# A change to a kernel

A Trainium2 kernel in raw Bass. Each change is traced through the code before it is run; then its result is given, and at the end why.

## The inputs

From the reference program:

~~~python
D_MODEL = 1024
BATCH = 1
SEQ = 1024
DEPTH = 1
GRID_W = 64
CTX_LEN = 256
MLA_HEADS = 8
QK_NOPE = 64
QK_ROPE = 32
V_HEAD = 64
Q_LORA = 384
KV_LORA = 256
Q_BLOCK = 128
ROPE_THETA = 10000.0
MLA_SCALE = (QK_NOPE + QK_ROPE) ** -0.5
M_HEADS = 4
M_DQK = 64
M_DV = 128
CHUNK = 128
N_EXPERTS = 32
TOP_K = 4
D_FF = 1024
SWIGLU_LIMIT = 7.0
SWIGLU_ALPHA = 1.702
MOE_BLOCK = 128
EPS = 1e-6
MLA_WIDTH = MLA_HEADS * V_HEAD
MLSTM_WIDTH = M_HEADS * M_DV
MIX_WIDTH = MLA_WIDTH + MLSTM_WIDTH
IN_SPLITS = (Q_LORA, KV_LORA, QK_ROPE, M_HEADS * M_DQK, M_HEADS * M_DQK, MLSTM_WIDTH, MLSTM_WIDTH, 4 * M_HEADS)
IN_WIDTH = sum(IN_SPLITS)
kernel_name = "hybrid_mla_mlstm_moe_dit_block"
_drawn_inputs = setup_inputs
def setup_inputs(seed: int = 0) -> dict:
    key = jax.random.key(seed)
    ks = jax.random.split(key, 24)
    L, D = DEPTH, D_MODEL
    nrm = lambda k, shape, scale: jax.random.normal(k, shape, jnp.float32) * scale
    gain = lambda k, shape: 1.0 + nrm(k, shape, 0.05)
    b_gates = (nrm(ks[9], (L, 4, M_HEADS), 0.3) + jnp.array([0.0, 3.0, 0.0, 3.0], jnp.float32)[None, :, None]).reshape(L, 4 * M_HEADS)
    return {
        "x": nrm(ks[0], (BATCH, SEQ, D), 1.0),
        "c": nrm(ks[1], (BATCH, D), 1.0),
        "ctx": nrm(ks[2], (BATCH, CTX_LEN, D), 1.0),
        "c_ctx": nrm(ks[3], (D,), 1.0),
        "w_mod": nrm(ks[4], (L, D, 6 * D), D ** -0.5),
        "b_mod": nrm(ks[5], (L, 6 * D), 0.01),
        "norm1_g": gain(ks[6], (L, D)),
        "w_in": nrm(ks[7], (L, D, IN_WIDTH), D ** -0.5),
        "b_gates": b_gates,
        "q_norm_g": gain(ks[8], (L, Q_LORA)),
        "w_uq": nrm(ks[10], (L, Q_LORA, MLA_HEADS * (QK_NOPE + QK_ROPE)), Q_LORA ** -0.5),
        "kv_norm_g": gain(ks[11], (L, KV_LORA)),
        "w_ukv": nrm(ks[12], (L, KV_LORA, MLA_HEADS * (QK_NOPE + V_HEAD)), KV_LORA ** -0.5),
        "m_norm_g": gain(ks[13], (L, MLSTM_WIDTH)),
        "w_out": nrm(ks[14], (L, MIX_WIDTH, D), MIX_WIDTH ** -0.5),
        "norm2_g": gain(ks[15], (L, D)),
        "router_w": nrm(ks[16], (L, D, N_EXPERTS), D ** -0.5),
        "router_b": nrm(ks[17], (L, N_EXPERTS), 0.01),
        "w_gu": nrm(ks[18], (L, N_EXPERTS, D, 2 * D_FF), D ** -0.5),
        "b_gu": nrm(ks[19], (L, N_EXPERTS, 2 * D_FF), 0.01),
        "w_down": nrm(ks[20], (L, N_EXPERTS, D_FF, D), D_FF ** -0.5),
        "b_down": nrm(ks[21], (L, N_EXPERTS, D), 0.01),
        "final_norm_g": gain(ks[22], (D,)),
    }
def setup_inputs(seed=0):
    import zlib
    import numpy as np
    out = dict(_drawn_inputs(seed))
    spreads = {}
    factors = {'q_norm_g': 6.347, 'router_b': 3.201, 'b_gu': 8.0, 'b_down': 8.0}
    for name, (base, spread) in spreads.items():
        noise = np.random.default_rng([zlib.crc32(name.encode()), seed]).standard_normal(out[name].shape)
        drawn = base * np.exp(spread * noise) if base else spread * noise
        out[name] = __import__('jax').numpy.asarray(drawn.astype(out[name].dtype))
    for name, factor in factors.items():
        out[name] = (out[name] * factor).astype(out[name].dtype)
    return out
~~~

## The kernel

This version passes the check below. Parts that the changes do not touch are left out, as marked.

~~~python
from collections import namedtuple
from contextlib import contextmanager
import numpy as np
import concourse.bass as bass
from concourse import mybir
F32 = mybir.dt.float32
F32R = mybir.dt.float32r
BF16 = mybir.dt.bfloat16
I32 = mybir.dt.int32
U32 = mybir.dt.uint32
ALU = mybir.AluOpType
ACT = mybir.ActivationFunctionType
AX = mybir.AxisListType
P = 128
D = 1024
KD = D // P
SEQ = 1024
CTX = 256
TX = SEQ // P
TC = CTX // P
NT = TC + TX
KEYS = SEQ + CTX
EPS = 1e-6
QL, KVL, NOPE, ROPE, VH, HEADS = 384, 256, 64, 32, 64, 8
MH, MQK, MV = 4, 64, 128
# ... lines 26 to 66 left out
def phase_modulation(nc, a, m, PS):
    WIDE = 2 * D
    with semaphores(nc, "modulation") as sem:
# ... lines 70 to 89 left out
        with nc.Block() as block:
# ... lines 91 to 105 left out
            def _(pool):
                pool.memset(m.csilu[:, :, :], 0.0)
                pool.memset(m.ident[:, :], 0.0).then_inc(s_id, 1)
# ... lines 109 to 139 left out
            def _(pe):
                pe.wait_ge(s_id, 2)
                pe.wait_ge(s_rows, 32)
                pe.transpose(PS[:, 2, 0:16], crow[:, :], m.ident[0:16, 0:16]).then_inc(s_ct, 1)
                pe.wait_ge(s_v, 6 * 16)
                pe.transpose(PS[:, 3, 0:N_COLS], vrows[:, :], m.ident[0:N_COLS, 0:N_COLS]).then_inc(s_vt, 1)
# ... lines 146 to 162 left out
            def _(act):
# ... lines 164 to 170 left out
                act.dma_start(m.bgates[:, :], a["b_gates"].to_broadcast([P, 16])).then_inc(s_ld, 16)
# ... lines 172 to 178 left out
                act.activation(st[:, 3:4], st[:, 0:1], ACT.Ln, bias=m.eps[:, 0:1], scale=1.0 / D).then_inc(s_st, 1)
                act.wait_ge(s_st, 2)
                act.activation(st[:, 4:5], st[:, 3:4], ACT.Exp, scale=-0.5).then_inc(s_st, 1)
def phase_projection(nc, a, m, PS):
# ... lines 183 to 185 left out
    with semaphores(nc, "projection") as sem:
# ... lines 187 to 197 left out
        s_q, s_lat, s_o = sem("cq_done"), sem("ckv_done"), sem("o_gate_done")
# ... lines 199 to 263 left out
        def spread(sp, x):
            i, d = TC + (x - 1) // 2, (x - 1) % 2
            t, b = ORDER[d][i], x % 4
            sp.dma_start(m.rowm[b].rearrange("p h n -> p (h n)"), a["rowm"][t:t + 1, d, :].to_broadcast([P, MH * P])).then_inc(m.s_bc[b], 16)
            for e in range(2):
                sp.dma_start(m.roww[b][64 * e:64 * e + 64, :, :].rearrange("p c n -> p (c n)"),
                             a["roww"][t:t + 1, d, e, :].to_broadcast([64, 2 * P])).then_inc(m.s_bc[b], 16)
        m.spread, m.ORDER = spread, ORDER
        with nc.Block() as block:
            @block.gpsimd
            def _(pool):
                pool.memset(bm[:, :, :], 0.0).then_inc(s_bz, 1)
                pool.wait_ge(s_o, TX)
# ... lines 277 to 293 left out
                for n, t, d in CTX:
# ... lines 295 to 297 left out
                    pool.tensor_tensor(m.kw[d][:, :, :], m.mk[:, t, :].rearrange("p (h n) -> p h n", h=MH),
                                       w.to_broadcast([P, MH, MQK]), ALU.mult).then_inc(s_kw, 1)
            @block.sync
            def _(sp):
# ... lines 302 to 333 left out
                for d in range(2):
                    dst = a["rowm"][:, d, :].rearrange("t (h n) -> h t n", n=P)
                    sp.dma_start(dst, rm[32 * d:32 * d + MH, :].rearrange("h (t n) -> h t n", n=P)).then_inc(s_rows, 16)
                    for e in range(2):
                        dst = a["roww"][:, d, e, :].rearrange("t (c n) -> c t n", n=P)
                        sp.dma_start(dst, rwi[32 * d + e:32 * d + MH:2, :].rearrange("c (t n) -> c t n", n=P)).then_inc(s_rows, 16)
# ... lines 340 to 343 left out
            def _(act):
# ... lines 345 to 367 left out
                def sweep_hi(u):
# ... lines 369 to 372 left out
                    else:
                        act.wait_ge(s_o, u - 1)
# ... lines 375 to 411 left out
                for u in range(TX):
# ... lines 413 to 416 left out
                    act.wait_ge(s_o, u + 1)
                    act.activation(m.og[:, u, :], PS[:, u % 2, :], ACT.Copy).then_inc(s_eo, 1)
                for t in range(NT):
# ... lines 420 to 430 left out
                    if t == 1:
                        act.wait_ge(s_fa, 1)
                        chain.done(act.activation(gln[:, :, :], gab[:, :, :], ACT.Exp, scale=-1.0))
                        act.activation(gln[:, :, :], gln[:, :, :], ACT.Ln, bias=1.0).then_inc(s_fl, 1)
# ... lines 435 to 445 left out
            def _(dve):
# ... lines 447 to 516 left out
                def last(r, d, t):
# ... lines 518 to 538 left out
                def gate_rows():
                    dve.wait_ge(s_gT, 1)
                    rows = PS[:, G0:G0 + 3, :].rearrange("p b n -> p (b n)")
# ... lines 542 to 549 left out
                def maxima(lo, hi):
                    for i in range(lo, hi):
                        for d in range(2):
                            t, p0 = ORDER[d][i], DIRS[d][0]
                            ins = dve.tensor_tensor_scan(chunk(rm, d, t), chunk(ra, d, t), chunk(ra, d, t),
                                                         mprev[p0:p0 + MH, t:t + 1], ALU.max, ALU.max)
                        gd.done(ins)
                        for d in range(2):
                            t, p0 = ORDER[d][i], DIRS[d][0]
                            nxt = ORDER[d][i + 1] if i + 1 < NT else NT
                            ins = dve.tensor_tensor(mprev[p0:p0 + MH, nxt:nxt + 1], last(rb, d, t), last(rm, d, t), ALU.add)
                        gd.done(ins)
                def exponents():
                    mp = mprev[:, 0:NT].rearrange("p (t o) -> p t o", o=1)
                    dve.tensor_tensor(c3(rwi), c3(rm), mp.to_broadcast([ROWS, NT, P]), ALU.subtract).then_inc(s_ex, 1)
# ... lines 565 to 641 left out
            def _(pe):
# ... lines 643 to 651 left out
                def split_group(bank, n, high, low, wh, wl, signal, lows_ready, first=False):
                    for k in range(KD):
                        if first:
# ... lines 655 to 662 left out
                for t in range(NT):
# ... lines 664 to 669 left out
                    split_group(2, 512, xh[t % 2], xl, lambda k: wKVh[:, k, :], lambda k: wKVl[:, k, :], s_kv, (s_xl, t + 1), first=(t == 0))
# ... lines 671 to 694 left out
                for u in range(TX):
# ... lines 696 to 698 left out
                    split_group(u % 2, 512, sxh[u % 2], sxl[u % 2], lambda k: wOh[:, k, :], lambda k: wOl[:, k, :], s_o, (s_sl, u + 1))
                pe.wait_ge(s_wB, 16 * KD)
                rows = PS[:, G0:G0 + 3, :].rearrange("p b n -> p (b n)")
                def gate_transposes():
# ... lines 703 to 705 left out
                    for t in range(NT):
                        tr = pe.transpose(rows[:, t * P:(t + 1) * P], gg[:, t, :], m.ident[:, :])
                    tr.then_inc(s_gT, 1)
                def column_transposes(pair, tiles):
# ... lines 710 to 713 left out
                    for q, r in enumerate(tiles):
                        for t in range(NT):
                            x = q * NT + t
                            tr = pe.transpose(rows[:, x * ROWS:(x + 1) * ROWS], r[:, t * P:(t + 1) * P], m.ident[0:ROWS, 0:ROWS])
# ... lines 718 to 736 left out
                for t in range(NT):
# ... lines 738 to 752 left out
                    if u >= 0:
                        for k in range(QK_):
                            pe.transpose(T[:, k * P:(k + 1) * P], cqn[:, k * P:(k + 1) * P], m.ident[:, :])
                    for k in range(KVK):
                        pe.transpose(T[:, (4 + k) * P:(5 + k) * P], ckvn[:, k * P:(k + 1) * P], m.ident[:, :])
                    if u >= 0:
                        pe.transpose(T[:, QL:QL + P], m.mk[:, t, 0:P], m.ident[:, :])
                        pe.transpose(T[:, 7 * P:8 * P], m.mk[:, t, P:2 * P], m.ident[:, :])
                    pe.transpose(T[0:ROPE, 6 * P:7 * P], krn[:, :], m.ident[:, :]).then_inc(s_cT, 1)
# ... lines 762 to 768 left out
def phase_mlstm(nc, a, m, PS):
# ... lines 770 to 772 left out
    with semaphores(nc, "mlstm") as sem:
# ... lines 774 to 787 left out
        wv = m.at("wv", [P, KVL // P, HEADS, VH], F32, m.W + 36864)
        m.early = m.early + [wv]
        uq = a["w_uq"].rearrange("l (k p) (h n) -> p (l k) h n", p=P, n=NOPE + ROPE)
        ukv = a["w_ukv"].rearrange("l (k p) (h n) -> p (l k) h n", p=P, n=NOPE + VH)
        EARLY = [(wq0[:, :, 0:NOPE + ROPE], uq[:, :, 0, :]), (wk0[:, :, :], ukv[:, :, 0, 0:NOPE]),
# ... lines 793 to 804 left out
        with nc.Block() as block:
            @block.sync
            def _(sp):
                for x, i, d in STEPS[4:]:
# ... lines 809 to 811 left out
                    if x - 5 < len(EARLY):
                        dst, src = EARLY[x - 5]
                        sp.dma_start(dst, src).then_inc(s_pre, 16)
                sp.wait_ge(s_pre, 16 * len(EARLY))
            @block.gpsimd
            def _(pool):
                for x, i, d in STEPS:
# ... lines 819 to 828 left out
                    pool.tensor_tensor(kw[d][:, :, :], m.mk[:, t, :].rearrange("p (h n) -> p h n", h=MH),
                                       w.to_broadcast([P, MH, MQK]), ALU.mult).then_inc(s_kw, 1)
# ... lines 831 to 844 left out
            def _(dve):
# ... lines 846 to 853 left out
                for x, i, d in STEPS:
# ... lines 855 to 859 left out
                    den, top, inv = (small[:, q, :].rearrange("p (c e) -> p c e", e=2) for q in range(3))
                    c.done(dve.scalar_tensor_tensor(out=den, in0=NUM[:, :, :, MV], scalar=-1.0, in1=em, op0=ALU.mult, op1=ALU.max))
                    c.done(dve.tensor_tensor(top, NUM[:, :, :, MV], den, ALU.max))
                    c.done(dve.reciprocal(inv, top))
                    r = inv.unsqueeze(3).to_broadcast([P, 2, 2, MV])
                    first = x <= TX
                    dst = m.hsum[:, t - TC, :] if first else other[:, :]
                    ins = dve.tensor_tensor(dst.rearrange("p (c e n) -> p c e n", c=2, e=2), NUM[:, :, :, 0:MV], r, ALU.mult)
# ... lines 868 to 873 left out
                    if not first:
# ... lines 875 to 877 left out
            def _(pe):
                def scores(x, i, d):
# ... lines 880 to 882 left out
                    cols = slice((t - TC) * P, (t - TC + 1) * P)
                    for h in range(MH):
                        e, k = h % 2, h // 2
                        rows = slice(MQK * e, MQK * e + MQK)
                        mm = pe.matmul(score_bank(x, h), m.mkT[rows, k, cols], m.mqT[rows, k, cols], start=True, stop=True)
# ... lines 888 to 890 left out
                for x, i, d in STEPS:
# ... lines 892 to 903 left out
                    for h in range(MH):
                        e, k = h % 2, h // 2
                        rows = slice(MQK * e, MQK * e + MQK)
                        pe.matmul(NUM[:, k, e, 0:MV + 1], qw[d][rows, k, :], cst[d][rows, k, :], start=(h < 2), stop=False, skip_group_check=True)
# ... lines 908 to 913 left out
                        scores(*STEPS[x + 1])
def phase_attention(nc, a, m, PS):
    DQ = NOPE + ROPE
    NQ = SEQ // P
# ... lines 918 to 923 stand in the diff
        s_w = [sem("head_weights_in0"), sem("head_weights_in1")]
        s_wo, s_vh = sem("w_out_in"), sem("head_v_ready")
        s_rot, s_aug = sem("rotated_weights_ready"), sem("max_partner_rows_set")
        s_krh, s_krl = sem("shared_keys_hi"), sem("shared_keys_lo")
# ... lines 928 to 930 left out
        s_s, s_mx, s_nt, s_nr = sem("scores_done"), sem("max_ready"), sem("max_transposed"), sem("max_rows_ready")
        s_gv, s_gl, s_gr, s_gc = sem("mlstm_square_sums"), sem("mlstm_log"), sem("mlstm_rstd_raw"), sem("mlstm_gate_chain")
        s_ov, s_ot, s_acc, s_cs = sem("values_kept"), sem("values_transposed"), sem("key_tiles_summed"), sem("summing_constants")
        s_st, s_ex, s_pv, s_rc, s_o = sem("key_scores_done"), sem("exps_ready"), sem("pv_done"), sem("sums_inverted"), sem("attention_written")
        s_ls = sem("sums_logged")
        (m.w_out,), m.after_w_out = m.run(SB0 + 4608 + 4 * TX * MH * MV, [("w_out", [P, KD, D], F32)])
        base = m.W + 4 * TX * MH * MV
        items, end = m.run(base, [
            ("attnT", [P, HEADS // 2, SEQ], F32), ("qTh0", [AUG, SEQ], F32R), ("qTh1", [AUG, SEQ], F32R),
# ... lines 940 to 942 left out
        items, end = m.run(m.early_end, [
            ("negmax", [P, NQ], F32), ("acc0", [P, HALF], F32),
            ("pairI", [P, VH], F32), ("qraw", [DQ, SEQ], F32), ("rtmp", [P, HALF], F32),
            ("msv", [P, 4, MH], F32), ("msln", [P, MH], F32)])
        negmax, acc0, pair_i, qraw, rtmp, msv, msln = items
# ... lines 948 to 952 left out
        (probT, acc1, vall), at_end = m.run(end, [("probT", [P, NT, HALF], F32), ("acc1", [P, HALF], F32), ("vall", [P, NT, HEADS, VH], F32)])
        oT = m.at("oT", [P, HALF], F32, m.tabs_at)
        acc = (acc0, acc1)
        KH = KEYS // 2
        assert at_end <= 229344
        (v0, v1, ones), _ = m.run(m.after_w_out, [("v0", [P, NT, VH], F32), ("v1", [P, NT, VH], F32), ("ones", [P, VH], F32)])
# ... lines 959 to 970 left out
        ukv = a["w_ukv"].rearrange("l (k p) (h n) -> p (l k) h n", p=P, n=NOPE + VH)
        CH = ((0, 512), (512, 512), (1024, 256))
        flat = PS[:, S0:S0 + 3, :].rearrange("p b n -> p (b n)")
        inv = rtmp
        def heads(eng, body):
            body(0, 0, True)
            with eng.Fori(0, HEADS // 2 - 2) as i:
                for j in range(2):
                    body(2 * i + (j + 1), 1 - j, True)
            body(HEADS - 3, 1, True)
            body(HEADS - 2, 0, True)
            body(HEADS - 1, 1, False)
        with nc.Block() as block:
            @block.sync
            def _(sp):
# ... lines 986 to 991 left out
                with sp.Fori(1, HEADS // 2) as i:
# ... lines 993 to 997 left out
                sp.wait_ge(s_kp, HEADS)
                for dst, row in ((g1bc, M_G1), (s2bc, M_SC2), (sh2bc, M_SH2)):
                    sp.dma_start(dst[:, :], a["mod"][0:1, row:row + D].to_broadcast([P, D])).then_inc(s_oe, 16)
                sp.dma_start(n2bc[:, :], a["norm2_g"].to_broadcast([P, D])).then_inc(s_oe, 16)
                sp.dma_start(rbbc[:, :], a["router_b"].to_broadcast([P, NE])).then_inc(s_oe, 16)
                sp.dma_start(rw[:, :, :], a["router_w"].rearrange("l (k p) n -> p (l k) n", p=P)).then_inc(s_oe, 16)
                sp.wait_ge(s_pv, 2 * (HEADS - 1))
# ... lines 1005 to 1009 left out
            def _(pool):
                def add(h, half, op):
                    done = 18 * h + (9 * half + op)
                    pool.wait_ge(s_ex, h * NST + (NT * half + op + 2))
                    if op:
                        pool.wait_ge(s_acc, done)
                        pool.tensor_tensor(acc[half][:, :], acc[half][:, :], probT[:, op + 1, :], ALU.add).then_inc(s_acc, 1)
                    else:
                        pool.tensor_tensor(acc[half][:, :], probT[:, 0, :], probT[:, 1, :], ALU.add).then_inc(s_acc, 1)
                def body(h, j, more):
                    for half in range(2):
                        if not (isinstance(h, int) and h == 0):
# ... lines 1022 to 1027 left out
                for e in range(2):
                    pool.tensor_copy(pair_i[64 * e:64 * e + VH, :], m.ident[64 * e:64 * e + VH, 64 * e:64 * e + VH]).then_inc(s_cs, 1)
# ... lines 1030 to 1032 left out
                pool.memset(ones[:, :], 1.0).then_inc(s_cs, 1)
                heads(pool, body)
            @block.scalar
            def _(act):
# ... lines 1037 to 1046 left out
                def mixer_rstd(h):
                    x = m.hsum[:, bass.ds(h, 1), :].rearrange("p t n -> p (t n)")
                    for k in range(MH):
                        act.activation(msq[:, :], x[:, k * MV:(k + 1) * MV], ACT.Square, accum_out=msv[:, 2, k:k + 1]).then_inc(s_gv, 1)
                        act.wait_ge(s_gv, MH * h + (k + 1))
                    act.activation(msln[:, :], msv[:, 2, :], ACT.Ln, bias=m.eps[:, 0:1], scale=1.0 / MV).then_inc(s_gl, 1)
                    act.wait_ge(s_gl, h + 1)
# ... lines 1054 to 1060 stand in the diff
                    for n in range(lo, hi):
                        act.wait_ge(s_st, h * NST + (n + 1))
                        if n >= NT or not (isinstance(h, int) and h == 0):
                            act.wait_ge(s_acc, 18 * h + (9 * (n // NT) + max(n % NT, 1) - 9))
                        act.activation(probT[:, n % NT, :], PS[:, T0 + n % 3, :], ACT.Exp).then_inc(s_ex, 1)
                def v_copies(lo, hi):
                    for t in range(lo, hi):
                        act.wait_ge(s_vp, t + 1)
                        act.activation(vall[:, t, :, 0:VH], PS[:, T0 + t % 3, :].rearrange("p (h n) -> p h n", h=HEADS), ACT.Copy).then_inc(s_v, 1)
# ... lines 1070 to 1072 left out
                v_copies(0, 2)
                q_hi(0, 0)
                k_hi(0, 0)
                v_copies(2, NT)
                act.wait_ge(s_v, NT)
# ... lines 1078 to 1095 stand in the diff
                for k in range(m.W_EARLY):
                    act.activation(m.w_hi[k][:, :], m.w_out[:, k, :], ACT.Copy).then_inc(s_wh, 1)
                sums_inverse(HEADS - 1, 1)
            @block.vector
            def _(dve):
# ... lines 1101 to 1108 left out
                def q_rope(h):
                    for c in range(2):
                        dve.wait_ge(s_qp, 2 * h + (c + 1))
                        cols = slice(512 * c, 512 * c + 512)
                        dve.tensor_scalar(qraw[0:NOPE, cols], PS[0:NOPE, S0 + c, :], SCALE, None, ALU.mult)
                        dve.tensor_tensor(qraw[NOPE:DQ, cols], PS[NOPE:DQ, S0 + c, :], cst[NOPE:DQ, cols], ALU.mult)
                        dve.tensor_tensor(rtmp[NOPE:DQ, :], PS[96:128, S0 + c, :], cst[96:128, cols], ALU.mult).then_inc(s_qc, 1)
# ... lines 1116 to 1120 left out
                def q_lo(h, j):
                    dve.wait_ge(s_qh, h + 1)
                    dve.tensor_tensor(qTl[j][0:DQ, :], qraw[:, :], qTh[j][0:DQ, :].bitcast(F32), ALU.subtract).then_inc(s_ql, 1)
                def maxima(h, lo, hi):
                    for u in range(lo, hi):
                        dve.wait_ge(s_s, h * NQ + (u + 1))
                        dve.tensor_reduce(negmax[:, u:u + 1], flat[:, 0:KEYS], AX.X, ALU.max, negate=True).then_inc(s_mx, 1)
# ... lines 1128 to 1134 stand in the diff
                    dve.tensor_copy(oT[:, :], PS[:, O0, :]).then_inc(s_ov, 1)
                def output(h, j, half):
# ... lines 1137 to 1143 stand in the diff
                    c, x, o = Chain(dve, s_gc, 6 * h), row_tile(m.hsum, h), row_tile(m.og, h)
                    v, r, tmp = msv[:, 0, :], msv[:, 1, :], msv[:, 3, :]
                    dve.wait_ge(s_gr, h + 1)
                    dve.tensor_scalar(v, msv[:, 2, :], 1.0 / MV, EPS, ALU.mult, ALU.add).then_inc(s_gc, 1)
                    dve.scalar_tensor_tensor(out=tmp, in0=r, scalar=-0.5, in1=r, op0=ALU.mult, op1=ALU.mult).then_inc(s_gc, 1)
# ... lines 1149 to 1153 left out
                    c.done(dve.tensor_tensor(x3, x3, r.rearrange("p (h o) -> p h o", o=1).to_broadcast([P, MH, MV]), ALU.mult))
                    c.done(dve.tensor_tensor(x, x, o, ALU.mult))
                dve.sem_inc(s_o, 1)
# ... lines 1157 to 1164 left out
                maxima(0, 0, 2)
                q_lo(0, 0)
                maxima(0, 2, 6)
                max_rows(0, 0, 0)
                maxima(0, 6, NQ)
                def body(h, j, more):
                    first = isinstance(h, int) and h == 0
                    if not first:
                        values_out(h - 1, 1)
                    if more and not (isinstance(h, int) and h + 2 == HEADS):
# ... lines 1175 to 1197 stand in the diff
                    dve.tensor_tensor(m.w_lo[:, k, :], m.w_out[:, k, :], m.w_hi[k][:, :].bitcast(F32), ALU.subtract).then_inc(s_wl, 1)
                w_lo(0)
                values_out(HEADS - 1, 1)
                w_lo(1)
                output(HEADS - 1, 1, 1)
                w_lo(2)
            @block.tensor
            def _(pe):
                def project_q(h, j):
                    pe.wait_ge(s_rot, h + 1)
                    if not (isinstance(h, int) and h == 0):
                        pe.wait_ge(s_mx, h * NQ)
                    for c in range(2):
                        for k in range(QL // P):
                            mm = pe.matmul(PS[:, S0 + c, :], wqh[j][:, k, :], m.cqT[:, k, 512 * c:512 * c + 512],
                                           start=(k == 0), stop=(k == QL // P - 1))
                        mm.then_inc(s_qp, 1)
                def project_k(h, j):
                    pe.wait_ge(s_qr, h + 1)
                    for c, (lo, w) in enumerate(((0, 512), (512, KH - 512))):
                        for k in range(KVL // P):
                            for e in range(2):
                                mm = pe.matmul(PS[NOPE * e:NOPE * e + NOPE, S0 + c, 0:w], wkh[j][:, k, :], m.ckvT[:, k, KH * e + lo:KH * e + lo + w],
# ... lines 1221 to 1229 left out
                def scores(h, j, u):
                    if u == 0:
                        if isinstance(h, int) and h == 0:
# ... lines 1233 to 1235 left out
                    else:
                        pe.wait_ge(s_mx, h * NQ + u)
                    for c, (lo, w) in enumerate(CH):
                        mm = pe.matmul(PS[:, S0 + c, 0:w], qTh[j][0:DQ, u * P:(u + 1) * P], kTh[j][0:DQ, lo:lo + w], start=True, stop=True)
                    mm.then_inc(s_s, 1)
                def max_rows(h, half):
# ... lines 1242 to 1248 stand in the diff
                        if isinstance(h, int) and h == 0:
                            pe.wait_ge(s_krl, 1)
                            pe.wait_ge(s_aug, 2)
                        pe.wait_ge(s_ql, h + 1)
                    if t == 0:
                        pe.wait_ge(s_nr, 2 * h + (n // NT + 1))
                    if n >= 3:
                        pe.wait_ge(s_ex, h * NST + (n - 2))
                    for i, (k, x, rows) in enumerate(((kTh, qTh, AUG), (kTl, qTh, DQ), (kTh, qTl, DQ))):
                        mm = pe.matmul(PS[:, T0 + n % 3, :], k[j][0:rows, t * P:(t + 1) * P], x[j][0:rows, q], start=(i == 0), stop=(i == 2))
# ... lines 1259 to 1265 stand in the diff
                        mm = pe.matmul(PS[VH * e:VH * e + VH, O0, :], v[j][:, 2 * i + e, :], probT[:, 2 * i + e, :],
                                       start=(i == 0), stop=(i == NT // 2 - 1))
# ... lines 1268 to 1277 stand in the diff
                project_v(1)
                project_k(0, 0)
                project_v(2)
                project_v(3)
                for u in range(NQ):
# ... lines 1283 to 1285 left out
                    if u == 5:
                        max_rows(0, 0)
                pe.wait_ge(s_v, NT)
                pe.wait_ge(s_cs, 3)
                def body(h, j, more):
# ... lines 1291 to 1313 stand in the diff
                            weigh(h, j, half, which)
                heads(pe, body)
                output_rows(HEADS - 1, 1)
def phase_output(nc, a, m, PS):
    with semaphores(nc, "output") as sem:
        s_pad, s_bi, s_bp = sem("padding_rows_stored"), sem("expert_biases_in"), sem("expert_bias_parts")
        s_x = [sem("x_in0"), sem("x_in1")]
        s_cd, s_sel = sem("out_chain_dve"), sem("group_selector_ready")
        s_wh, s_wl = sem("w_out_hi_ready"), sem("w_out_lo_ready")
        s_tc, s_ch, s_cl = sem("mlstmT_in_psum"), sem("catT_hi_ready"), sem("catT_lo_ready")
        s_mm, s_x2 = sem("mixed_projected"), sem("residual_ready")
# ... lines 1325 to 1356 left out
        acc = a["acc"].rearrange("(t p) d -> t p d", p=P)
        h2d = a["h2"].rearrange("(t p) d -> t p d", p=P)
        with nc.Block() as block:
            @block.sync
            def _(sp):
# ... lines 1362 to 1365 left out
                for t in range(TX, TX + 2):
                    sp.dma_start(acc[t], junk[:, :]).then_inc(s_pad, 16)
                    sp.dma_start(h2d[t], junk[:, :]).then_inc(s_pad, 16)
                for t in range(TX):
# ... lines 1370 to 1377 left out
                    sp.dma_start(acc[t], x2[j][:, :]).then_inc(s_sx[j], 16)
# ... lines 1379 to 1384 left out
            def _(pool):
# ... lines 1386 to 1388 left out
                for g in range(4):
                    pool.tensor_copy(selg[32 * g:32 * g + NE, :], m.ident[32 * g:32 * g + NE, 32 * g:32 * g + NE]).then_inc(s_sel, 1)
                    pool.wait_ge(s_sel, g + 1)
                pool.wait_ge(s_bi, 48)
                for lo in range(0, 2 * FF, BC):
                    cols = slice(lo, lo + BC)
# ... lines 1395 to 1402 left out
            def _(act):
# ... lines 1404 to 1413 left out
                def square(t, j):
# ... lines 1415 to 1417 left out
                    act.activation(xst[:, 3:4], xst[:, 1:2], ACT.Ln).then_inc(s_ln, 1)
# ... lines 1419 to 1435 left out
            def _(dve):
# ... lines 1437 to 1455 left out
                def logits(t):
# ... lines 1457 to 1465 left out
                    js = slice(TOPK * t, TOPK * t + TOPK)
                    ch.done(dve.tensor_tensor(m.oh[:, js, :], lanes.rearrange("p (o e) -> p o e", o=1).to_broadcast([P, TOPK, NE]),
                                              m.ixf[:, t, :].unsqueeze(2).to_broadcast([P, TOPK, NE]), ALU.is_equal))
# ... lines 1469 to 1508 left out
            def _(pe):
                def mlstm_transposes(t):
# ... lines 1511 to 1513 left out
                    for k in range(4):
                        tr = pe.transpose(PS[:, 7, k * P:(k + 1) * P], m.hsum[:, t, k * P:(k + 1) * P], m.ident[:, :])
                    tr.then_inc(s_tc, 1)
                def project(t, j, k):
                    if t == 0 and k >= m.W_EARLY:
                        pe.wait_ge(s_wl, k - m.W_EARLY + 1)
                    for n in range(2):
                        cols = slice(512 * n, 512 * n + 512)
# ... lines 1522 to 1524 left out
                def h2_transposes(t, j):
# ... lines 1526 to 1530 left out
                    for k in range(KD):
                        tr = pe.transpose(PS[:, 4 + k // 4, (k % 4) * P:(k % 4 + 1) * P], h2[j][:, k * P:(k + 1) * P], m.ident[:, :])
# ... lines 1533 to 1606 left out
def phase_route(nc, a, m, PS):
    TK = TX * TOPK
    with semaphores(nc, "route") as sem:
# ... lines 1610 to 1632 left out
        more, end = m.run(end, [
# ... lines 1634 to 1656 left out
        with nc.Block() as block:
# ... lines 1658 to 1665 left out
            def _(pool):
                gs = gt.rearrange("p t k -> p (t k)")
                pool.wait_ge(s_gs, 1)
                pool.tensor_tensor(ohg[:, :, :], oh[:, :, :], gs.unsqueeze(2).to_broadcast([P, TK, NE]), ALU.mult).then_inc(s_ohg, 1)
# ... lines 1670 to 1672 left out
                pool.tensor_tensor(first_of[:, :], tok1, tok1[:, 0:1].to_broadcast([P, TX]), ALU.subtract).then_inc(s_fn, 1)
                pool.tensor_tensor(first_no[:, :, 0], mask[:, :, 0], lane.to_broadcast([P, TX]), ALU.mult).then_inc(s_fn, 1)
# ... lines 1675 to 1687 left out
                for c in range(TX // CH):
                    n, js = TOPK * CH, slice(TOPK * CH * c, TOPK * CH * (c + 1))
                    pool.wait_ge(s_cs, c + 1)
                    pool.tensor_tensor(pairs[:, js, 1, :], colsel[:, js, :], gs[:, js].unsqueeze(2).to_broadcast([P, n, NBLK]), ALU.mult).then_inc(s_pair, 1)
            @block.scalar
            def _(act):
# ... lines 1694 to 1700 left out
                for c in range(2):
                    act.wait_ge(s_sq, c + 1)
                    act.activation(first_sel[:, c, :, :], first_sq[:, c, :, :], ACT.Relu, scale=-1.0, bias=ones[:, 0:1]).then_inc(s_fs, 1)
# ... lines 1704 to 1711 left out
            def _(pe):
                pe.wait_ge(s_cn, 1)
                pe.matmul(PS[:, 0, 0:TX * NE], upper[:, :], mask[:, :, :], start=True, stop=True)
                pe.matmul(PS[:, 1, 0:TX * NE], ones[:, :], mask.rearrange("p t e -> p e t"), start=True, stop=True).then_inc(s_cum, 1)
                pe.wait_ge(s_pl, 1)
                pe.matmul(PS[:, 6, 0:2 * NE], ones[0:NE, :], plan.rearrange("r a e -> r (a e)"), start=True, stop=True).then_inc(s_cc, 1)
                pe.wait_ge(s_vm, 1)
                pe.matmul(PS[:, 7, 0:NE], ones[0:NE, :], visitm[:, :], start=True, stop=True).then_inc(s_ev, 1)
# ... lines 1720 to 1730 left out
                for c in range(TX // CH):
# ... lines 1732 to 1734 left out
                    if c == TX // CH - 1:
                        pe.matmul(PS[:, 3, 0:NS], ones[0:NE, :], cmp_t[:, :], start=True, stop=True).then_inc(s_blk, 1)
# ... lines 1737 to 1740 left out
            def _(dve):
# ... lines 1742 to 1754 left out
                dve.tensor_tensor(gt[:, :, :], gt[:, :, :], bc(gsum[:, :].unsqueeze(2), [P, TX, TOPK]), ALU.mult).then_inc(s_gs, 1)
# ... lines 1756 to 1798 left out
                for c in range(TX // CH):
# ... lines 1800 to 1804 left out
                    dve.tensor_tensor(colsel[:, js, :], bc(grid[:, 0:NBLK].unsqueeze(1), [P, n, NBLK]),
                                      bc(colf[:, js].unsqueeze(2), [P, n, NBLK]), ALU.is_equal).then_inc(s_cs, 1)
                    dve.tensor_tensor(rowsel[:, js, :], bc(iota.unsqueeze(1), [P, n, P]), bc(lanef[:, js].unsqueeze(2), [P, n, P]), ALU.is_equal).then_inc(s_mask, 1)
# ... lines 1808 to 1832 left out
def phase_experts(nc, a, m, PS):
# ... lines 1834 to 1837 left out
    with semaphores(nc, "experts") as sem:
# ... lines 1839 to 1872 left out
        rows = m.at("rows", [P, TX, D], F32, W0 + 5 * 8192)
# ... lines 1874 to 1886 left out
        s_r, s_nw, s_rn, s_o = sem("rstd_raw"), sem("rstd_chain"), sem("rstd_ready"), sem("out_ready")
# ... lines 1888 to 1906 left out
        with nc.Block() as block:
            @block.sync
            def _(sp):
                sp.dma_start(g2bc[:, :], a["mod"][0:1, M_G2:M_G2 + D].to_broadcast([P, D])).then_inc(s_gb, 16)
# ... lines 1911 to 1944 left out
                for g in range(4):
                    src = a["acc"][2 * g * P:2 * (g + 1) * P, :].rearrange("(t p) d -> p t d", p=P)
                    sp.dma_start(rows[:, 2 * g:2 * g + 2, :], src).then_inc(s_in[g], 16)
                sp.wait_ge(s_lo, lo + 10)
                sp.dma_start(fgain[:, :], a["final_norm_g"].unsqueeze(0).to_broadcast([P, D])).then_inc(s_fg, 16)
                for t in range(TX):
                    sp.wait_ge(s_o, t + 1)
# ... lines 1952 to 2162 left out
            def _(act):
# ... lines 2164 to 2254 left out
                def squares(t):
                    act.wait_ge(s_sum, t + 1)
                    act.activation(sqj[:, :], rows[:, t, :], ACT.Square, accum_out=ss[:, t:t + 1]).then_inc(s_ss, 1)
                def rstd(t):
                    col = slice(t, t + 1)
                    act.wait_ge(s_v, t + 1)
                    act.activation(lg[:, col], var[:, col], ACT.Ln).then_inc(s_ln, 1)
# ... lines 2262 to 2269 left out
            def _(dve):
# ... lines 2271 to 2285 left out
                dve.tensor_copy(sel[:, :], m.esel[:, 0:1].to_broadcast([96, P])).then_inc(s_sel, 1)
# ... lines 2287 to 2293 left out
                def clamped(parts, j, v, before):
                    dve.wait_ge(s_used, v * NW + (4 * j + 4))
                    first = before + len(parts) * j
# ... lines 2297 to 2305 left out
                def hidden(parts, j, before):
                    first = before + len(parts) * j
                    for p, part in enumerate(parts):
                        n = H // part.tiles if part.tiles else H
                        dve.wait_ge(s_cd, first + (p + 1))
                        dve.wait_ge(s_sg, first + (p + 1))
# ... lines 2312 to 2322 left out
                def selector(v):
                    dve.wait_ge(s_bias, v + 1)
                    dve.tensor_copy(sel[:, :], m.esel[:, bass.ds(v + 1, 1)].to_broadcast([96, P])).then_inc(s_sel, 1)
# ... lines 2326 to 2435 left out
                def add(t):
# ... lines 2437 to 2439 left out
                    dve.tensor_tensor(rows[:, t, :], rows[:, t, :], PS[:, s:s + 2, :].rearrange("p b n -> p (b n)"), ALU.add).then_inc(s_sum, 1)
                def scale(t):
                    dve.wait_ge(s_rn, t + 1)
                    dve.scalar_tensor_tensor(out=outs[:, t, :], in0=rows[:, t, :], scalar=rs[:, t:t + 1], in1=fgain[:, :],
                                             op0=ALU.mult, op1=ALU.mult).then_inc(s_o, 1)
# ... lines 2445 to 2453 left out
def build_program(nc, a, last=9):
# ... lines 2455 to 2457 left out
    a["acc"] = nc.dram_tensor("acc_dram", (SEQ + 2 * P, D), F32).ap()
    a["rowm"] = nc.dram_tensor("rowm_dram", (NT, 2, MH * P), F32).ap()
    a["roww"] = nc.dram_tensor("roww_dram", (NT, 2, 2, 2 * P), F32).ap()
    a["h2"] = nc.dram_tensor("h2_dram", (SEQ + 2 * P, D), F32).ap()
    (m.ident, m.cols, m.s1x, m.s1c, m.csilu, m.eps, m.bgates, m.cs_tab, m.sn_tab), end = m.run(SB0, [
        ("ident", [P, P], F32), ("cols", [P, N_COLS], F32), ("s1x", [P, KD], F32), ("s1c", [P, KD], F32),
        ("csilu", [P, KD, 32], F32), ("eps", [P, 1], F32), ("bgates", [P, 16], F32),
        ("cs_tab", [P, NT, ROPE], F32), ("sn_tab", [P, NT, ROPE], F32)])
# ... lines 2466 to 2476 left out
    with nc.psum_tensor("PS", [P, 8, 512], F32) as PS:
# ... lines 2478 to 2482 left out
def rope_tables():
# ... lines 2484 to 2486 left out
    inv = (np.float32(10000.0) ** (-np.arange(pairs, dtype=np.float32) / np.float32(pairs))).astype(np.float32)
# ... lines 2488 to 2525 left out
~~~

## The check

Each version is built for the chip and then run in the instruction-level simulator with its race detector on. The run must end, and the outputs must be finite and agree with the reference within bounds. A version can fail by a data race, a semaphore race, a deadlock, NaN or inf, wrong values, a read of memory that it has not written, or a refusal by the build. The simulator fills memory that was never written with NaN and refuses most reads of bytes that still belong to an earlier tile. The race detector takes semaphore waits and drains, with what follows from them, as order. Queue order serves between TensorE's matmuls and transposes, except in the row-tile case below; on another engine it does not order a compute instruction's write after an earlier compute instruction's read, whatever the distance. It also counts as data races, when nothing orders them, two engines on one PSUM bank and 32-partition quadrant, reads included; two matmuls from different row tiles of one tiling mode into one bank and quadrant; and two Pool instructions in which different Q7 cores both read or both write the same 16 partitions, the cores being counted from each operand's start partition. A wait on an engine's compute instruction covers its earlier compute instructions. Most reads of SBUF or PSUM bytes last written under another tensor's name are refused, padding included.

## Change 1, to the kernel above

~~~diff
--- before.py
+++ after.py
@@ -918,6 +918,7 @@
     HALF = SEQ // 2
     NST = 2 * NT
     S0, T0, O0, R0 = 0, 3, 6, 7
+    MX = slice(256, 256 + P)
     HQ = NQ // 2
     AUG = DQ + HQ
     with semaphores(nc, "attention") as sem:
@@ -1054,7 +1055,7 @@
                     act.activation(msv[:, 1, :], msln[:, :], ACT.Exp, scale=-0.5).then_inc(s_gr, 1)
                 def sums_inverse(h, half):
                     act.wait_ge(s_ot, 2 * h + (half + 1))
-                    act.activation(inv[0:VH, :], PS[VH:P, O0, :], ACT.Ln).then_inc(s_ls, 1)
+                    act.activation(inv[0:VH, :], PS[VH:P, R0, :], ACT.Ln).then_inc(s_ls, 1)
                     act.wait_ge(s_ls, 2 * h + (half + 1))
                     act.activation(inv[0:VH, :], inv[0:VH, :], ACT.Exp, scale=-1.0).then_inc(s_rc, 1)
                 def exps(h, lo, hi):
@@ -1078,18 +1079,17 @@
                 head_v(0, 0)
                 def body(h, j, more):
                     mixer_rstd(h)
-                    if not (isinstance(h, int) and h == 0):
-                        sums_inverse(h - 1, 1)
                     exps(h, 0, 4)
                     if more:
                         q_hi(h + 1, 1 - j)
                         k_hi(h + 1, 1 - j)
                     exps(h, 4, NT)
+                    if not (isinstance(h, int) and h == 0):
+                        sums_inverse(h - 1, 1)
                     if more:
                         head_v(h + 1, 1 - j)
-                    exps(h, NT, NT + 3)
+                    exps(h, NT, NST)
                     sums_inverse(h, 0)
-                    exps(h, NT + 3, NST)
                 heads(act, body)
                 act.wait_ge(s_wo, 16)
                 act.wait_ge(s_gc, 6 * HEADS)
@@ -1128,7 +1128,7 @@
                 def max_rows(h, j, half):
                     dve.wait_ge(s_nt, 2 * h + (half + 1))
                     rows = qTh[j][DQ:AUG, half * HALF:(half + 1) * HALF].rearrange("r (c n) -> r c n", c=HQ)
-                    dve.tensor_tensor(rows, PS[0:HQ, R0, 0:P].unsqueeze(1).to_broadcast([HQ, HQ, P]),
+                    dve.tensor_tensor(rows, PS[0:HQ, S0 + 2, MX].unsqueeze(1).to_broadcast([HQ, HQ, P]),
                                       m.ident[0:HQ, 0:HQ].unsqueeze(2).to_broadcast([HQ, HQ, P]), ALU.mult).then_inc(s_nr, 1)
                 def values_out(h, half):
                     dve.wait_ge(s_pv, 2 * h + (half + 1))
@@ -1137,7 +1137,7 @@
                     dve.wait_ge(s_rc, 2 * h + (half + 1))
                     halves = m.attnT[VH * j:VH * j + VH, :, :].rearrange("p c (a n) -> p (c a) n", a=2)
                     dst = halves[:, bass.ds(h - j + half, 1), :].rearrange("p c n -> p (c n)")
-                    dve.tensor_tensor(dst, PS[0:VH, O0, :], inv[0:VH, :], ALU.mult).then_inc(s_o, 1)
+                    dve.tensor_tensor(dst, PS[0:VH, R0, :], inv[0:VH, :], ALU.mult).then_inc(s_o, 1)
                 def row_tile(tile, t):
                     return tile[:, bass.ds(t, 1), :].rearrange("p t n -> p (t n)")
                 def mixer_gate(h):
@@ -1175,23 +1175,23 @@
                         swap(h + 2, j)
                     if more:
                         q_rope(h + 1)
-                    if not first:
-                        output(h - 1, 1 - j, 1)
                     max_rows(h, j, 1)
                     mixer_gate(h)
                     if more:
                         k_lo(h + 1, 1 - j)
-                        maxima(h + 1, 0, 2)
+                        maxima(h + 1, 0, 1)
+                    if not first:
+                        output(h - 1, 1 - j, 1)
+                    if more:
+                        maxima(h + 1, 1, 2)
                     values_out(h, 0)
                     if more:
                         maxima(h + 1, 2, 4)
+                        q_lo(h + 1, 1 - j)
+                        maxima(h + 1, 4, 5)
+                        max_rows(h + 1, 1 - j, 0)
+                        maxima(h + 1, 5, NQ)
                     output(h, j, 0)
-                    if more:
-                        maxima(h + 1, 4, 5)
-                        q_lo(h + 1, 1 - j)
-                        maxima(h + 1, 5, 6)
-                        max_rows(h + 1, 1 - j, 0)
-                        maxima(h + 1, 6, NQ)
                 heads(dve, body)
                 def w_lo(k):
                     dve.wait_ge(s_wh, k + 1)
@@ -1242,7 +1242,7 @@
                     pe.wait_ge(s_mx, h * NQ + HQ * (half + 1))
                     if half == 1 or not (isinstance(h, int) and h == 0):
                         pe.wait_ge(s_nr, 2 * h + half)
-                    pe.transpose(PS[0:HQ, R0, 0:P], negmax[:, HQ * half:HQ * half + HQ], m.ident[:, :]).then_inc(s_nt, 1)
+                    pe.transpose(PS[0:HQ, S0 + 2, MX], negmax[:, HQ * half:HQ * half + HQ], m.ident[:, :]).then_inc(s_nt, 1)
                 def key_scores(h, j, n):
                     t, q = n % NT, slice(n // NT * HALF, (n // NT + 1) * HALF)
                     if n == 0:
@@ -1259,7 +1259,8 @@
                     mm.then_inc(s_st, 1)
                 def weigh(h, j, half, i):
                     if i == 0:
-                        pe.wait_ge(s_o, 2 * h + (half + 1))
+                        if half == 1 or not (isinstance(h, int) and h == 0):
+                            pe.wait_ge(s_ov, 2 * h + half)
                         pe.wait_ge(s_vh, h + 1)
                     pe.wait_ge(s_ex, h * NST + (NT * half + 2 * i + 2))
                     for e in range(2):
@@ -1268,10 +1269,11 @@
                     if i == NT // 2 - 1:
                         mm.then_inc(s_pv, 1)
                 def output_rows(h, half):
+                    pe.wait_ge(s_o, 2 * h + (half + 1))
                     pe.wait_ge(s_ov, 2 * h + (half + 1))
                     pe.wait_ge(s_acc, 18 * h + (9 * half + 9))
-                    pe.matmul(PS[0:VH, O0, :], pair_i[:, :], oT[:, :], start=True, stop=True)
-                    mm = pe.matmul(PS[VH:P, O0, :], ones[:, :], acc[half][:, :], start=True, stop=True)
+                    pe.matmul(PS[0:VH, R0, :], pair_i[:, :], oT[:, :], start=True, stop=True)
+                    mm = pe.matmul(PS[VH:P, R0, :], ones[:, :], acc[half][:, :], start=True, stop=True)
                     mm.then_inc(s_ot, 1)
                 project_q(0, 0)
                 project_v(0)
@@ -1291,23 +1293,23 @@
                     if more:
                         project_q(h + 1, 1 - j)
                     max_rows(h, 1)
-                    if not (isinstance(h, int) and h == 0):
-                        output_rows(h - 1, 1)
                     for n in range(4):
                         key_scores(h, j, n)
                     if more:
                         project_k(h + 1, 1 - j)
+                    if not (isinstance(h, int) and h == 0):
+                        output_rows(h - 1, 1)
                     for n in range(4, NT):
                         key_scores(h, j, n)
                     todo = [(0, i) for i in range(NT // 2)] + [(None, n) for n in range(NT, NST)] + [(1, i) for i in range(NT // 2)]
-                    slot = {0: 0, 2: 1, 5: 2, 8: 3, 10: 4, 13: 5, 16: 6, 18: 7}
+                    slot = {0: 0, 2: 1, 5: 2, 7: 3, 9: 4, 11: 5, 13: 6, 15: 7}
                     for n, (half, which) in enumerate(todo):
-                        if n == 8:
-                            output_rows(h, 0)
                         if more and n in slot:
                             scores(h + 1, 1 - j, slot[n])
                         if more and n == 12:
                             max_rows(h + 1, 0)
+                        if n == 15:
+                            output_rows(h, 0)
                         if half is None:
                             key_scores(h, j, which)
                         else:
~~~

### Trace

1. The diff in order.
   - `MX = slice(256, 384)`, a column range of a PSUM bank.
   - ACT `sums_inverse` reads bank 7 (`R0`) in place of bank 6.
   - ACT body: `sums_inverse(h - 1, 1)` moves behind `exps(h, 4, NT)`, and `sums_inverse(h, 0)` behind all exps.
   - DVE `max_rows` reads bank 2 at `MX` in place of bank 7.
   - DVE `output` reads bank 7.
   - DVE body: `output(h-1)` moves later. The next head's `max_rows` now stands between maxima 4 and 5, with `q_lo` earlier and `output(h, j, 0)` last.
   - PE `max_rows` transposes into bank 2 at `MX`.
   - `weigh` waits on `s_ov` in place of `s_o`. `output_rows` gains the `s_o` wait and writes bank 7.
   - PE body: `output_rows` moves, and the slot table changes.

2. Operands. `MX` is 128 fp32 columns, bytes 1024 to 1535 of a 2 KiB bank. The third score chunk is `(1024, 256)`, columns 0 to 255 of bank 2, so the bytes are disjoint. The transpose clears has_written bits over the bank (the Trainium skill, PSUM page, says bits and not data). The score matmuls are single groups with `start=True, stop=True`, so lost bits harm nothing. The DVE operand is one PSUM tensor input, which is legal.

3. Bank 7. Can `output_rows(h, 0)` overwrite rows that DVE still reads? It waits `s_o >= 2h + 1`. `s_o` starts with one `dve.sem_inc(s_o, 1)`, so for h=3 a value of 7 means six outputs done, the last being `output(2, ., 1)`. ACT's earlier read is covered through `s_rc`, which that output waited for. For h=0, 1 comes from the initial increment. That place closes.

4. Bank 6. `weigh(h, j, half, 0)` overwrites after `s_ov >= 2h + half`: for h=0, half=1 that is 1, the copy of half 0; for h=3, half=0 it is 6, the copy of (2,1). Nothing but `values_out` reads bank 6 now. It closes.

5. Deadlock, middle head h=3. DVE waits in `output(2, ., 1)` for `s_rc` 6. ACT reaches `sums_inverse(2, 1)` after ten exps, and PE issues `output_rows(2, 1)` before key scores 4 to 9, then all ten; neither needs maxima of head 4. At todo index 2 PE needs maximum 0 of head 4, which DVE does before `output`. At index 5 scores 2 needs maximum 1, after `output`, and `values_out(3,0)` needs `s_pv` from index 4. At index 15 PE issues scores 7, then `output_rows(3, 0)`, whose `s_ov` 7 comes from `values_out(3, 0)`. `weigh(1, 0)` needs the same 7. On the last head `more` is false, and the order still advances. No cycle appears in the printed lines.

6. Bank 2 in the body, the next head g=h+1. PE order: scores 4 (index 9), scores 5 (index 11), transpose (index 12), scores 6 (index 13). Scores 5 waits `s_mx >= 8g + 5`, so maximum 4 has finished before the transpose. DVE then stands at `max_rows(h + 1, 1 - j, 0)`, waiting on `s_nt`, before maximum 5. So no DVE read of bank 2 runs beside the transpose. Scores 6 waits `s_mx >= 8g + 6`, maximum 5, which comes after the DVE `max_rows` read. It closes here because DVE's order is maximum 4, `max_rows`, maximum 5.

7. Does the prologue for head 0 have that order? It is unchanged on DVE:
   `maxima(0, 0, 2)`, `q_lo(0, 0)`, `maxima(0, 2, 6)`, `max_rows(0, 0, 0)`, `maxima(0, 6, NQ)`.
   Maximum 5 stands before `max_rows` here. On PE, `for u in range(NQ):` has three omitted lines, then `if u == 5:` and `max_rows(0, 0)`. The loop body ends there, so the score call for u must lie in the omitted lines, ahead of the transpose.

8. The values at u=5. Scores 5 waits `s_mx >= 5`, writes banks 0 to 2, and raises `s_s` to 6. In the printed lines PE next enters `max_rows(0, 0)`: `pe.wait_ge(s_mx, h * NQ + HQ * (half + 1))` is `s_mx >= 4`, already met. The condition `half == 1 or not (h == 0)` is false, so there is no `s_nr` wait. The transpose then writes `PS[0:4, 2, 256:384]`, quadrant 0 of bank 2.

9. On DVE meanwhile, maximum 5 waits `s_s >= 6`, met at the same moment, and runs `dve.tensor_reduce(negmax[:, 5:6], flat[:, 0:KEYS], ...)`. `KEYS` is 1280, so it reads banks 0 and 1 and columns 0 to 255 of bank 2 on all 128 partitions, quadrant 0 included. It would raise `s_mx` to 6, which PE does not await before the transpose. DVE's `s_nt` wait comes only after this reduce, so it gives no order either. The columns differ, but the Trainium skill's PSUM page states that two engines on one bank and quadrant collide at any address.

10. Could the omitted PE lines hold an order? `scores` as printed waits only for `s_mx` 5 at u=5. Any value projection there uses the T banks fed back by ACT. A wait on `s_mx` 6 has no purpose in the earlier form, where the transpose went to bank 7. The printed waits order nothing past maximum 4.

11. Second half, briefly. `max_rows(h, 1)` waits `s_mx >= 8h + 8`, so every maximum of the head is done. DVE's read of `MX` must precede scores 0 of the next head; that wait's lines (1233 to 1235) are left out, so this place stays undecided.

12. Ranking. The prologue's transpose beside maximum 5 comes first in the run, in head 0, before any changed body executes. The detector goes by order and not by timing, so it should be reported on every schedule. Values may well come out right, since the bytes differ. The forecast is a data race as a PSUM bank conflict on bank 2, quadrant 0.

Verdict before the run: it fails with a data race (chance of passing: 6 in 100).

### Result

The version failed with a data race.

~~~text
PsumBankConflict: PSUM bank conflict (core 0): DVE READ(PS) and the earlier PE WRITE(PS) both use PSUM bank 2, partitions 0-31, and nothing orders them: the earlier instruction is PE instruction #1767 and engine DVE is only synchronized with PE instructions through #1764.
Prior Instruction I-5956 :  PE Matmult wait:S[attention_max_ready]>=4 out=[dt.float32@PS_set+1280:[[4096, 4], [1, 128]]] in=[dt.float32@ident_49_set:[[128, 128], [1, 128]], dt.float32@negmax_3947_set:[[8, 128], [1, 4]]] start_tensor_calc=True stop_tensor_calc=True is_transpose=True tile_size=(128, 32) tile_position=(0, 0)  update:S[attention_max_transposed]++1
Current Instruction I-5376 : DVE TensorReduce wait:S[attention_scores_done]>=6 out=[dt.float32@negmax_3947_set+5:[[8, 128], [1, 1]]] in=[dt.float32@PS_set:[[4096, 128], [1, 1280]]] op=AluOpType.max axis=AxisListType.X negate=True  update:S[attention_max_ready]++1
~~~

## Trying a fix

Steps 7 to 9 found this fault. The current DVE TensorReduce writes `negmax` column 5 after `attention_scores_done` 6. The earlier PE transpose awaits only `attention_max_ready` 4 and writes `PS` from element 1280, bank 2 column 256. The prologue needs the body's order: maximum 4, `max_rows`, maximum 5.

~~~diff
--- before.py
+++ after.py
@@ -1165,7 +1165,7 @@
                 maxima(0, 0, 2)
                 q_lo(0, 0)
-                maxima(0, 2, 6)
+                maxima(0, 2, 5)
                 max_rows(0, 0, 0)
-                maxima(0, 6, NQ)
+                maxima(0, 5, NQ)
                 def body(h, j, more):
                     first = isinstance(h, int) and h == 0
~~~

Scores 5 already waits for maximum 4, so the transpose follows it. DVE now waits on `s_nt` before maximum 5, and scores 6 waits for maximum 5, hence for the `MX` read. PE reaches the transpose without maximum 5, so no cycle appears. The remaining risk is scores 0 of the next head against the second `MX` read; a wait for `k_lo` in the left-out lines likely covers it. Chance of passing: 83 in 100.

The patched version passed the check.

The pass shows that the body's order cures the prologue and that the check finds no fault left; the patched version was not run on a chip. The same edit also orders a second pair on bank 2 that the failing run did not report: with maximum 5 ahead of `max_rows`, scores 6 waited only for maximum 5, so its write was not ordered after DVE's `MX` read. The patch cures the fault and keeps the whole change. It gives up only the freedom of head 0's maximum 5 to run before the transpose and the `MX` read or beside them, and that of scores 6 to run beside that read. The forecast's link through `k_lo` to scores 0 guessed at left-out lines: the pass shows an order there, not which line gives it.

## Why change 1 failed

The deciding rule is the check's: two engines on one PSUM bank and quadrant need an order, reads included, whatever the columns. The Trainium skill's PSUM page agrees. Before the change the transpose and DVE's `max_rows` read stood in bank 7, which the reduce never touches, so the prologue's order did not matter.

On a chip, by that page, nothing arbitrates: accesses that meet in the same cycle raise `PSUM_COLLISION` and can corrupt the read. Whether these two would meet depends on timing (not run).

The trace in hindsight. The forecast was right, and steps 7 to 9 decided it. The trace did not name the prologue's second unordered pair, scores 6 against DVE's `MX` read, though step 6 checks that pair in the body. Steps 7 and 10 leaned on left-out PE lines, and step 10 partly guessed at their purpose. The failing result settles that doubt: the left-out lines order nothing that joins this pair. That run stopped at head 0, so it left step 6's finding on the loop body and step 11's open question about scores 0 after `max_rows(h, 1)` untested. The patched version kept both places as the change made them and passed, so the check finds both ordered.

To carry over. When a PSUM scratch result moves into unused columns of a bank that another engine reads, check that engine's accesses to the bank for order, in the prologue as well as the reordered loop body; disjoint columns do not separate them.
